# A change to a kernel

A Trainium2 kernel in raw Bass. Each change is traced through the code before it is run; then its result is given, and at the end why.

## The inputs

From the reference program:

~~~python
D_MODEL = 1024
BATCH = 1
SEQ = 128
DEPTH = 2
DEC_BATCH = 1
DEC_SEQ = 128
PAST_LEN = 128
GRID_W = 64
N_EVEN = (DEPTH + 1) // 2
N_ODD = DEPTH // 2
POOL_WINDOWS = (2, 4, 8, 16)
POOL_GROUPS = 4
POOL_GROUP_DIM = D_MODEL // 8
POOL_DIM = POOL_GROUPS * POOL_GROUP_DIM
HEAD_DIM = 64
N_Q_HEADS = (D_MODEL // 2) // HEAD_DIM
N_KV_HEADS = 2
Q_PER_KV = N_Q_HEADS // N_KV_HEADS
Q_DIM = N_Q_HEADS * HEAD_DIM
KV_DIM = N_KV_HEADS * HEAD_DIM
ATTN_WINDOW = 128
ATTN_BLOCK = 128
ATTN_SCALE = HEAD_DIM ** -0.5
ROPE_BASE = 10000.0
ROPE_AXIS_DIM = HEAD_DIM // 2
IN_AB = POOL_DIM + Q_DIM + 2 * KV_DIM
MIX_AB = POOL_DIM + Q_DIM
CONV_DIM = D_MODEL
CONV_WIDTH = 31
N_GROUPS = 4
EXPERTS_PER_GROUP = 4
N_EXPERTS = N_GROUPS * EXPERTS_PER_GROUP
TOP_K_IN_GROUP = 2
EXPERT_HIDDEN = D_MODEL // 2
EPS = 1e-6
NEG_BIG = -1e30
kernel_name = "hybrid_pool_swa_conformer_hmoe_dit_step"
~~~

The reference program's inputs, by name, type and shape:

~~~text
x_prompt: float32 [1, 128, 1024]
x_sample: float32 [1, 128, 1024]
cache_k: float32 [1, 1, 128, 2, 64]
cache_v: float32 [1, 1, 128, 2, 64]
c: float32 [1, 1024]
c_ctx: float32 [1024]
w_ada: float32 [2, 1024, 6144]
b_ada: float32 [2, 6144]
norm_mix_g: float32 [2, 1024]
norm_ffn_g: float32 [2, 1024]
w_in_ab: float32 [1, 1024, 1280]
pool_w: float32 [1, 4, 128, 128]
pool_scale: float32 [1, 512]
attn_sink: float32 [1, 8]
w_out_ab: float32 [1, 1024, 1024]
conv_w1: float32 [1, 1024, 2048]
conv_b1: float32 [1, 2048]
conv_dw: float32 [1, 31, 1024]
conv_dw_b: float32 [1, 1024]
conv_ln_g: float32 [1, 1024]
conv_ln_b: float32 [1, 1024]
conv_w2: float32 [1, 1024, 1024]
conv_b2: float32 [1, 1024]
router_grp: float32 [2, 1024, 4]
router_exp: float32 [2, 4, 1024, 4]
moe_w1: float32 [2, 16, 1024, 512]
moe_w3: float32 [2, 16, 1024, 512]
moe_w2: float32 [2, 16, 512, 1024]
final_g: float32 [1024]
~~~

## The kernel

This version passes the check below. Parts that the changes do not touch are left out, as marked.

~~~python
from contextlib import ExitStack
import numpy as np
import concourse.bass as bass
from concourse import mybir
from concourse.bass import IndirectOffsetOnAxis
P = 128
ALU = mybir.AluOpType
ACT = mybir.ActivationFunctionType
F32 = mybir.dt.float32
AX = mybir.AxisListType
D = 1024
DC = D // P
TG = 128
NT = 2 * TG
HD = 64
NH = 8
NE = 16
# ... lines 18 to 46 left out
PAIRS = NE // 2
CAP = 64
LIMITS = (CAP + 0.5, 2 * CAP + 0.5)
TW = 512
# ... lines 51 to 59 stand in the diff
def ada_keys(l, *parts):
    return [("ada", l, 2 * p + h) for p in parts for h in range(2)]
# ... lines 62 to 71 left out
ADA_MOST = max(len(keys) for keys in ADA_GROUPS)
# ... lines 73 to 78 left out
STREAM = weight_stream()
TILE = {key: n for n, key in enumerate(STREAM)}
SPARE, BENCH, BACK = SLOTS, SLOTS + 1, SLOTS + 2
def place_tiles():
# ... lines 83 to 85 left out
    slots, before, nxt = [], [], 0
    for n, key in enumerate(STREAM):
        expert = key[0] in ("w1", "w3", "w2")
        while True:
# ... lines 90 to 94 left out
            if slots[nxt] < BENCH or any(k[0] in ("w1", "w3", "w2") and k[1] == STREAM[nxt][1] for k in STREAM[n:]):
                free.append((slots[nxt], nxt))
            nxt += 1
        free.remove(fit[0])
        slots.append(fit[0][0])
        before.append(fit[0][1])
    turns = [slots[:n + 1].count(s) for n, s in enumerate(slots)]
    return slots, turns, before
SLOT, TURN, BEFORE = place_tiles()
# ... lines 104 to 110 stand in the diff
        def sem(name):
            return ctx.enter_context(nc.semaphore(name))
        ps = ctx.enter_context(nc.psum_tensor("ps", [P, 8, 512], F32))
        psx = ps[:, 0:4, :].rearrange("p b (h t) -> p (b h) t", h=2)
# ... lines 115 to 121 left out
        cst = sb("cst", [P, C_W])
# ... lines 123 to 164 left out
        work = sb("work", [P, 6144])
# ... lines 166 to 185 left out
        pick = [work[:, a * P:(a + 2) * P].rearrange("p (g j) -> p g j", g=2) for a in (0, 42)]
        pick_gate = work[:, 2 * P:4 * P].rearrange("p (g j) -> p g j", g=2)
        spread = work[:, 4 * P:6 * P]
        hsel = work[:, 6 * P:14 * P].rearrange("p (k j) -> p k j", k=DC)
        sil = work[:, 14 * P:18 * P]
        hid = work[:, 18 * P:22 * P]
        hidT = work[:, 22 * P:26 * P].rearrange("p (f j) -> p f j", f=FC)
        ysel = work[:, 26 * P:34 * P]
        hperm = work[:, 6 * P:22 * P].rearrange("p (k t) -> p k t", k=DC)
        gate_diag = work[:, 34 * P:38 * P].rearrange("p (n t) -> p n t", n=4)
        gatebc = work[:, 38 * P:42 * P].rearrange("p (u t) -> p u t", u=2)
        dense_act = [work[:, a * P:(a + 2) * P] for a in (34, 36, 44, 46)]
# ... lines 198 to 203 stand in the diff
        lg = sb("lg", [P, 2, 20])
# ... lines 205 to 211 stand in the diff
        rest = sb("rest", [P, 2, 2])
        over = sb("over", [P, PAIRS])
        path = sb("path", [P, PAIRS], mybir.dt.int32)
        ident = cst[:, C_ID:C_ID + P]
        rot = cst[:, C_ROT:C_ROT + P]
        cos = cst[:, C_COS:C_COS + P]
        sin = cst[:, C_SIN:C_SIN + P]
        sel = cst[:, C_SEL:C_SEL + 2 * ADA_MOST]
# ... lines 220 to 225 stand in the diff
        slot_full = [sem(f"slot_full{s}") for s in range(SLOTS + 3)]
        tiles_used = sem("tiles_used")
# ... lines 228 to 295 left out
        y_zeroed = sem("y_zeroed")
# ... lines 297 to 300 left out
        pick_ready = [sem(f"pick_ready_round{r}") for r in range(2)]
# ... lines 302 to 307 stand in the diff
        gather_done = [sem(f"gather_done_{r}") for r in ("round0", "round1", "again")]
# ... lines 309 to 316 left out
        ysel_done = [sem(f"ysel_done_round{r}") for r in range(2)]
        ysel_lo = [sem(f"ysel_lo_round{r}") for r in range(2)]
        ysel_hi = [sem(f"ysel_hi_round{r}") for r in range(2)]
        round_done = [sem(f"round_done{r}") for r in range(2)]
# ... lines 321 to 336 left out
        def place(n):
            return ring[:, SLOT[n], :] if SLOT[n] < SLOTS else (spare, bench, back)[SLOT[n] - SLOTS]
# ... lines 339 to 344 left out
        def used(eng, key):
            eng.wait_ge(tiles_used, TILE[key] + 1)
        def product(eng, done, kind, l, k):
            if k % 4 < 2:
                eng.wait_ge(done, k // 4 + 1)
            else:
                used(eng, (kind, l, k // 4))
        SOURCE = {
# ... lines 353 to 355 left out
            "cw1": lambda l, n: conv_w1[0, :, n * TW:(n + 1) * TW],
# ... lines 357 to 362 stand in the diff
        def _(sp):
            def load(key):
                n = TILE[key]
                src = SOURCE[key[0]](key[1], key[2])
                width = src.shape[1]
                dst = place(n)[:, 0:DC * width].rearrange("p (k n) -> p k n", k=DC)
                if BEFORE[n] is not None:
                    sp.wait_ge(tiles_used, BEFORE[n] + 1)
# ... lines 371 to 376 left out
            def load_experts(l):
# ... lines 378 to 383 left out
                for i in range(PAIRS):
                    for t in range(SLOTS):
                        n = first + SLOTS * i + t
                        if BEFORE[n] is not None:
                            sp.wait_ge(tiles_used, BEFORE[n] + 1)
# ... lines 389 to 407 left out
        def _(pe):
            def mm(out, lhsT, rhs, start=True, stop=True):
                return nc.tensor.matmul(out, lhsT, rhs, start=start, stop=stop, skip_group_check=True)
            def ada_rows(keys, j):
# ... lines 412 to 419 left out
                last.then_inc(tiles_used, 1)
# ... lines 421 to 477 left out
            def project(key, out, ready=None):
# ... lines 479 to 485 left out
                last.then_inc(tiles_used, 1)
# ... lines 487 to 497 left out
            last.then_inc(tiles_used, 1)
            pe.wait_ge(s_kv, 48)
            nc.tensor.transpose(ps[:, 4, NT + P:NT + 2 * P], cktok[:, :], ident).then_inc(qkv_done, 1)
# ... lines 501 to 503 left out
            mm(ps[:, 4, 0:P], rot, kT[:, 0, TG:NT]).then_inc(rot_done, 1)
# ... lines 505 to 553 left out
            for n in range(2):
# ... lines 555 to 566 left out
                last.then_inc(tiles_used, 1)
            norm_sums(1, DC // 2)
            def experts_of(l, i):
                return ([wtile((kind, l, 2 * i + u)) for u in range(2)] for kind in ("w1", "w3", "w2"))
            def tile_landed(l, i, j):
                landed(pe, STREAM[TILE["w1", l, 0] + SLOTS * i + j])
            def gather(which, i, half):
                for k in range(4 * half, 4 * half + 4):
                    for g in range(2):
# ... lines 576 to 581 stand in the diff
                                               hrows[:, k * P:(k + 1) * P], ident)
                last.then_inc(gather_done[0], 1)
            def locate(l, i, out):
                pe.wait_ge(picked[0], l * PAIRS + i + 1)
                for g in range(2):
                    last = mm(out, pick[i % 2][:, g, :], token[:, g:g + 1], g == 0, g == 1)
                last.then_inc(at_done, 1)
            def compact(l, i, r):
                n = i + l * PAIRS
                w1, w3, w2 = experts_of(l, i)
                ahead = r == 0 and i + 1 < PAIRS
                for w, bank, j in ((w1, 6, 0), (w3, 7, 2)):
# ... lines 594 to 598 left out
                    else:
                        pe.wait_ge(spread_ready[r], n + 1)
                    for k in range(DC):
                        if j == 0 and k == 4:
# ... lines 603 to 611 stand in the diff
                            last = mm(ps[c, bank, :], hsel[:, k, c], w[u][:, k, :], k == 0, k == DC - 1)
                        if k == 0 and j == 2 and r == 0:
                            pe.wait_ge(hid_done[r], n * 2 + 1)
                            pe.sem_inc(tiles_used, 2)
# ... lines 616 to 622 stand in the diff
                        pe.sem_inc(tiles_used, 2)
                    if f % 2 == 0:
                        pe.wait_ge(hid_ready[r], n * 2 + (f // 2 + 1))
                    last = nc.tensor.transpose(ps[:, 6 + f // 2, (f % 2) * P:(f % 2 + 1) * P],
                                               hid[:, f * P:(f + 1) * P], ident)
                    if f % 2:
# ... lines 629 to 635 stand in the diff
                    if ahead:
                        pe.wait_ge((hsel_lo, hsel_hi)[h][0], n + 2)
                    for f in range(FC):
                        if h == 0 and f % 2 == 0:
                            pe.wait_ge((hidT_lo[r], hidT_hi[r])[f // 2], n + 1)
                        for u in range(2):
# ... lines 642 to 648 stand in the diff
                    if m == 4:
# ... lines 650 to 656 stand in the diff
                n = i + l * PAIRS
                w1, w3, w2 = experts_of(l, i)
                pe.wait_ge(mod_taken, (6, 9)[l])
                pe.wait_ge(y_zeroed, l + 1)
                for k in range(DC):
                    for g in range(2):
                        at = (2 * k + g) % 4 * P
                        last = nc.tensor.transpose(ps[:, 4 + k // 2, at:at + P], htok[:, g, k * P:(k + 1) * P], ident)
# ... lines 665 to 667 left out
                mm(ps[:, 4, :], ones[:, :], gate_diag).then_inc(gatebc_done, 1)
                pe.wait_ge(gatebc_ready, n + 1)
                for u in range(2):
# ... lines 671 to 680 left out
                    for f in range(FC):
                        pe.wait_ge(dense_act_ready, n * 2 * FC + (FC * u + f + 1))
                        for m in range(DC):
                            last = mm(psx[:, m, :], w2[u][:, f, m * P:(m + 1) * P], dense_act[f],
                                      False, True)
                last.then_inc(round_done[1], 1)
# ... lines 687 to 692 stand in the diff
                        gather(1, i, 0)
                        gather(1, i, 1)
# ... lines 695 to 698 left out
                    with pe.Else():
# ... lines 700 to 703 left out
                        pe.sem_inc(ysel_done[1], 2)
                        pe.sem_inc(hid_done[1], 2)
                    pe.wait_ge(round_done[1], n + 1)
# ... lines 707 to 712 left out
            def moe(l, n):
# ... lines 714 to 734 left out
                mm(ps_rank[:, 2, :], ones[:, :], mask[:, 1, :], False, True).then_inc(rank_done, 1)
# ... lines 736 to 741 left out
                for i in range(PAIRS):
# ... lines 743 to 751 left out
                    pe.sem_inc(ysel_done[1], 2)
                    pe.sem_inc(hid_done[1], 2)
                    pe.sem_inc(round_done[1], 1)
# ... lines 755 to 762 left out
            for h in range(2):
# ... lines 764 to 778 left out
                pe.sem_inc(tiles_used, 2)
# ... lines 780 to 804 left out
            for n in range(2):
# ... lines 806 to 819 left out
                last.then_inc(tiles_used, 1)
# ... lines 821 to 843 left out
        def _(act):
# ... lines 845 to 847 left out
            act.dma_start(cst[:, :], shape_consts).then_inc(s_cst, 16)
# ... lines 849 to 872 left out
            def norm_act(n, shift, meanwhile=None, start=0):
# ... lines 874 to 877 left out
                nc.scalar.activation(root[:, :], ps_norm, ACT.Sqrt, bias=eps[:, 0:1],
                                     scale=1.0 / D).then_inc(root_ready, 1)
# ... lines 880 to 891 left out
            def take_part(keys):
# ... lines 893 to 896 left out
                nc.scalar.activation(part[:, n % 2, :], ps_part, ACT.Copy).then_inc(part_ready, 1)
# ... lines 898 to 904 left out
            nc.scalar.activation(apad[:, :, :, APAD:APAD + TG],
                                 psx[:, 0:4, :].rearrange("p c (g t) -> p c g t", g=2), ACT.Copy).then_inc(a_ready, 1)
            act.wait_ge(qkv_done, 1)
            nc.scalar.activation(kvctx[:, :], ps[:, 5, 0:2 * P], ACT.Copy).then_inc(kv_ready, 1)
            act.wait_ge(kv_ready, 1)
            act.dma_start(state_k[0, 0].rearrange("t h d -> t (h d)"), kvctx[:, 0:P]).then_inc(s_out, 16)
            act.dma_start(state_v[0, 0].rearrange("t h d -> t (h d)"), kvctx[:, P:2 * P]).then_inc(s_out, 16)
# ... lines 912 to 927 left out
            for b in (1, 3, 5):
                act.wait_ge(pt_done, b + 1)
                nc.scalar.activation(probsT[:, 4 * b:4 * b + 4, :], ps[:, b, :], ACT.Copy).then_inc(pt_ready, 1)
            act.wait_ge(pv_done, 1)
            nc.scalar.activation(mixT[:, 4:8, :], psx[:, 0:4, :], ACT.Copy).then_inc(mix_ready, 1)
            norm_act(1, (0, 24))
            take_part(ADA_ROOT[0])
            def take_low(which, count):
                act.wait_ge(gather_done[which], 2 * count + 1)
                nc.scalar.activation(hsel[:, 0:4, :], ps[:, 4, :].rearrange("p (k j) -> p k j", k=4),
                                     ACT.Copy).then_inc(hsel_lo[which], 1)
            def compact(l, i, r):
# ... lines 940 to 943 left out
                    take_low(0, n + 1)
# ... lines 945 to 952 stand in the diff
                for b in range(4):
                    last = nc.scalar.activation(hperm[:, 2 * b:2 * b + 2, :],
                                                ps[:, 4 + b, :].rearrange("p (k t) -> p k t", k=2), ACT.Copy)
# ... lines 956 to 963 left out
            def crowded(l, i):
                n = i + l * PAIRS
                with nc.body(f"act_crowded_{n}", parent=act_at[n], valid_engines=[mybir.EngineType.Activation]):
# ... lines 967 to 972 left out
                    with act.Else():
# ... lines 974 to 977 left out
                        act.sem_inc(ysel_lo[1], 1)
                    act.wait_ge(round_done[1], n + 1)
# ... lines 980 to 985 stand in the diff
                    nc.scalar.activation(htok[:, b // 2, :].rearrange("t (k p) -> t k p", k=DC)[:, :, rows],
                                         ps[:, b, :].rearrange("t (p k) -> t k p", k=DC),
                                         ACT.Copy).then_inc(htok_ready, 1)
                for b in range(4):
                    act.wait_ge(htok_ready, 4 * l + b + 1)
                    last = nc.scalar.activation(ps[:, b, :], cst[:, 0:512], ACT.Copy, scale=0.0)
                last.then_inc(y_zeroed, 1)
                act.wait_ge(gexp_in, l + 1)
                nc.scalar.activation(rs[:, 2:4, :], rs[:, 0:2, :], ACT.Exp).then_inc(gexp_out, 1)
                nc.scalar.activation(rg[:, 1], rg[:, 0], ACT.Exp).then_inc(gexp_out, 1)
                act.wait_ge(slot_ready, l + 1)
                take_low(0, l * PAIRS)
                for i in range(PAIRS):
# ... lines 999 to 1007 left out
                    act.sem_inc(ysel_lo[1], 1)
# ... lines 1009 to 1042 left out
            nc.scalar.activation(mean[:, :], ps[:, 0, 0:NT], ACT.Copy, scale=1.0 / D).then_inc(mean_ready, 1)
# ... lines 1044 to 1048 left out
            nc.scalar.activation(root[:, :], ps[:, 1, 0:NT], ACT.Sqrt, bias=eps[:, 0:1],
                                 scale=1.0 / D).then_inc(croot_ready, 1)
            for k in range(DC):
                act.wait_ge(cn_ready, k + 1)
                nc.scalar.activation(hT[:, k, :], conv[:, k, :], ACT.Silu, bias=vec[:, V_LNB + k:V_LNB + k + 1],
                                     scale=vec[:, V_LNG + k:V_LNG + k + 1]).then_inc(cs_ready, 1)
# ... lines 1055 to 1068 left out
            for b in range(3):
                act.wait_ge(out_t, b + 1)
                nc.scalar.activation(xtok[:, b // 2, (b % 2) * 512:(b % 2 + 1) * 512], ps[:, b, :],
                                     ACT.Copy).then_inc(out_ready[b // 2], 1)
# ... lines 1073 to 1079 left out
        def _(pool):
# ... lines 1081 to 1091 left out
            pool.dma_start(rows_dw[:, :], conv_dw[0, :, 0:D // 2]).then_inc(s_rows_dw, 16)
            whole = QUAD * (QUADS - 1)
            for j in range(QUAD):
                s = QUADS if j < TAPS - whole else QUADS - 1
                pool.dma_start(rows_q[0:s, :, j, :],
                               conv_dw[0, j:j + QUAD * (s - 1) + 1:QUAD, D // 2:D].rearrange(
# ... lines 1098 to 1100 left out
            pool.dma_start(poolw[:, :, :], pool_w[0].rearrange("g c d -> c g d")).then_inc(s_kv, 16)
            pool.sem_inc(small_issued, 1)
# ... lines 1103 to 1109 stand in the diff
            src, at = apad, 0
            for n in range(4):
# ... lines 1112 to 1114 left out
                nc.gpsimd.tensor_tensor(dst[:, n:4, :, 0:length], src[:, n:4, :, 0:length],
                                        src[:, n:4, :, step:step + length], ALU.add).then_inc(s_pool, 1)
                pool.wait_ge(s_pool, 3 * n + 1)
                lo = APAD - WINDOWS[n] // 2
                nc.gpsimd.tensor_tensor(mean4[:, :, :], dst[:, n, :, lo:lo + TG],
                                        icnt[:, n:n + 1, :].to_broadcast([P, 2, TG]), ALU.mult).then_inc(s_pool, 1)
                pool.wait_ge(s_pool, 3 * n + 2)
                last = nc.gpsimd.tensor_tensor(apad[:, n, :, APAD:APAD + TG], mean4[:, :, :],
                                               apad[:, n, :, APAD:APAD + TG], ALU.subtract).then_inc(s_pool, 1)
# ... lines 1124 to 1135 stand in the diff
                    nc.gpsimd.indirect_dma_start(hrows, None, hbuf[l], IndirectOffsetOnAxis(ap=row_at[:, 0:1], axis=0),
                                                 bounds_check=NT - 1, oob_is_err=False).then_inc(rows_in, 16)
            fetch_rows(0)
            pool.wait_ge(round_done[0], PAIRS)
            pool.wait_ge(s_out, 32)
            for u in ushift:
# ... lines 1142 to 1148 stand in the diff
            V = nc.vector
            def link(ins):
                chain[0] += 1
                ins.then_inc(s_dve, 1)
                dve.wait_ge(s_dve, chain[0])
# ... lines 1154 to 1186 left out
            for k in range(DC):
                dve.wait_ge(s_xt, k // 2 + 1)
                V.tensor_copy(xT[:, k, :], psx[:, k, :]).then_inc(x_ready, 1)
# ... lines 1190 to 1210 left out
            V.tensor_copy(qT, psx[:, 4:8, :]).then_inc(qraw_ready, 1)
# ... lines 1212 to 1225 left out
            V.tensor_tensor(qT[:, :, TG:NT], rt[:, 0:4, :], rt2[:, 0:4, :], ALU.add).then_inc(qk_ready, 1)
# ... lines 1227 to 1236 left out
            V.tensor_scalar(nmax[:, :, :], nmax[:, :, :], -1.0, None, ALU.mult).then_inc(nmax_ready, 1)
            dve.wait_ge(nmax_ready, 1)
            V.tensor_tensor(esink[:, :, :], nmax[:, :, :], sink[:, :].unsqueeze(1).to_broadcast([P, 2, NH]),
                            ALU.add).then_inc(nmax_ready, 1)
# ... lines 1241 to 1267 left out
            def wide(v, n=4):
                return v.unsqueeze(2).to_broadcast([P, 2, n])
            def route(l):
# ... lines 1271 to 1278 left out
                sel = rg[:, 3].unsqueeze(3).to_broadcast([P, 2, 4, 4])
# ... lines 1280 to 1291 left out
                V.tensor_tensor(mask[:, :, :].rearrange("p g (a e) -> p g a e", a=4), sel,
                                rg[:, 11].unsqueeze(2).to_broadcast([P, 2, 4, 4]), ALU.mult).then_inc(mask_ready, 1)
# ... lines 1294 to 1296 left out
                link(V.scalar_tensor_tensor(out=slot[:, :, 0:NE], in0=ps_rank[:, 0:2, :], scalar=1.0,
                                            in1=mask[:, :, :], op0=ALU.add, op1=ALU.mult))
                V.tensor_scalar(slot[:, :, 0:NE], slot[:, :, 0:NE], -1.0, None, ALU.add)
                link(V.tensor_reduce(crowd[:, :], ps_rank[:, 2, :].rearrange("p (i u) -> p i u", u=2), AX.X, ALU.max))
                link(V.tensor_scalar(over[:, :], crowd[:, :], LIMITS[1], None, ALU.is_gt))
                V.scalar_tensor_tensor(out=path[:, :], in0=crowd[:, :], scalar=LIMITS[0], in1=over[:, :],
                                       op0=ALU.is_gt, op1=ALU.add).then_inc(slot_ready, 1)
# ... lines 1304 to 1309 stand in the diff
                link(V.tensor_tensor(t0, t0, gsum, ALU.mult))
                link(V.reciprocal(t0, t0))
                link(V.tensor_tensor(rs[:, 9], rs[:, 2], t0, ALU.mult))
                link(V.tensor_tensor(rs[:, 10], rs[:, 3], t0, ALU.mult))
# ... lines 1314 to 1320 stand in the diff
            def take_at(l, i, found):
                q = i - 1 + l * FETCHED
                dve.wait_ge(at_done, q + 1)
                dve.wait_ge(rows_in, 16 * q)
                V.tensor_scalar(row_at[:, :], found, float(NOWHERE), None, ALU.add).then_inc(at_ready, 1)
            def choose_pick(l, i, r, chosen):
                shape = [P, 2, 2, CAP]
                e = slice(2 * i, 2 * i + 2)
                V.tensor_tensor(pick[i % 2].rearrange("p g (u j) -> p g u j", u=2),
                                iota[:, r * CAP:(r + 1) * CAP].unsqueeze(1).unsqueeze(1).to_broadcast(shape),
                                slot[:, :, e].unsqueeze(3).to_broadcast(shape), ALU.is_equal).then_inc(chosen[0], 1)
                dve.wait_ge(chosen[0], chosen[1])
            def choose_gate(i, done):
                shape = [P, 2, 2, CAP]
                e = slice(2 * i, 2 * i + 2)
                V.tensor_tensor(pick_gate.rearrange("p g (u j) -> p g u j", u=2),
                                pick[i % 2].rearrange("p g (u j) -> p g u j", u=2),
                                gate[:, :, e].unsqueeze(3).to_broadcast(shape), ALU.mult).then_inc(done, 1)
# ... lines 1339 to 1341 left out
            def take_high(which, count):
# ... lines 1343 to 1352 stand in the diff
                elif i + 1 < PAIRS:
                    choose_gate(i + 1, pick_ready[0])
# ... lines 1355 to 1360 stand in the diff
                    f = slice(2 * h, 2 * h + 2)
                    V.tensor_tensor(hid[:, h * 2 * P:(h + 1) * 2 * P].rearrange("s (f p) -> s f p", f=2),
# ... lines 1363 to 1375 stand in the diff
                                                   scalar=CAP - 0.5, in1=gate[:, :, 2 * i:2 * i + 2],
                                                   op0=ALU.is_gt, op1=ALU.mult)
# ... lines 1378 to 1380 left out
                V.tensor_tensor(gate_diag.rearrange("p (u g) t -> p u g t", u=2),
                                ident.unsqueeze(1).unsqueeze(1).to_broadcast(shape),
                                rest[:, :, :].rearrange("p g u -> p u g").unsqueeze(
                                    3).to_broadcast(shape), ALU.mult).then_inc(gdiag_ready, 1)
# ... lines 1385 to 1388 left out
                for u in range(2):
                    for m in range(FC):
                        turn = FC * u + m + 1
                        dve.wait_ge(dense_sil_ready, n * 2 * FC + turn)
                        V.tensor_tensor(dense_act[m], dense_act[m], gatebc[:, u, :],
                                        ALU.mult).then_inc(gated, 1)
                        dve.wait_ge(gated, n * 2 * FC + turn)
                        V.tensor_tensor(dense_act[m], dense_act[m], ps[:, 4 + m, NT:2 * NT],
                                        ALU.mult).then_inc(dense_act_ready, 1)
            def crowded(l, i):
                n = i + l * PAIRS
                with nc.body(f"dve_crowded_{n}", parent=dve_at[n], valid_engines=[mybir.EngineType.DVE]):
# ... lines 1401 to 1411 left out
                    with dve.Else():
# ... lines 1413 to 1417 left out
                        dve.sem_inc(spread_ready[1], 1)
# ... lines 1419 to 1421 left out
                        dve.sem_inc(ysel_hi[1], 1)
                    dve.wait_ge(round_done[1], n + 1)
                    take_high(2, n)
                    dve.br(f"dve_round_{n}")
            def experts(l):
# ... lines 1427 to 1433 left out
                for i in range(PAIRS):
# ... lines 1435 to 1443 left out
                    dve.sem_inc(spread_ready[1], 1)
# ... lines 1445 to 1448 left out
                    dve.sem_inc(ysel_hi[1], 1)
# ... lines 1450 to 1454 left out
                    dve.br(f"dve_round_{n}")
# ... lines 1456 to 1462 stand in the diff
            norm_dve(2, lambda k, g: gain[:, 1, 0, k, g:g + 1])
            V.memset(upad[:, :, :, 0:HALF], 0.0)
            link(V.memset(upad[:, :, :, HALF + TG:UL], 0.0))
            def quad_taps(j, a, b):
                shape = [P, QUADS, P // QUAD]
                for c in range(a, b):
                    last = V.tensor_tensor(qtap[j][c], quad_id.unsqueeze(1).to_broadcast(shape),
                                           dwq[:, j, c, :].unsqueeze(2).to_broadcast(shape), ALU.mult)
# ... lines 1471 to 1474 left out
            def glu(m):
                dve.wait_ge(sig_ready, m + 1)
                gates = sq[:, m, :].rearrange("p (g t) -> p g t", g=2)
                V.scalar_tensor_tensor(out=upad[:, m, :, HALF:HALF + TG] if m < TAP_CHUNKS else gates,
                                       in0=ps[:, m % 6, 0:NT].rearrange("p (g t) -> p g t", g=2),
                                       scalar=vec[:, V_CB1 + m:V_CB1 + m + 1], in1=gates,
                                       op0=ALU.add, op1=ALU.mult).then_inc(u_ready, 1)
            count = [0]
            upto = [0] * TAP_CHUNKS
            def tap(k, t):
                if t == 0:
                    dve.wait_ge(u_ready, k + 1)
                    V.tensor_scalar(cv[k], upad[:, k, :, 0:TG], dw[:, k, 0:1], vec[:, V_DWB + k:V_DWB + k + 1],
                                    ALU.mult, ALU.add).then_inc(tap_done, 1)
                else:
                    dve.wait_ge(tap_done, upto[k])
                    V.scalar_tensor_tensor(out=cv[k], in0=upad[:, k, :, t:t + TG], scalar=dw[:, k, t:t + 1],
                                           in1=cv[k], op0=ALU.mult, op1=ALU.add).then_inc(tap_done, 1)
# ... lines 1493 to 1510 left out
            for k in range(DC):
                V.tensor_tensor(conv[:, k, :], conv[:, k, :], rstd[:, :], ALU.mult).then_inc(cn_ready, 1)
# ... lines 1513 to 1520 left out
            for g in range(2):
                t = slice(g * TG, (g + 1) * TG)
                link(V.reciprocal(rstd[:, t], root[:, t]))
                for k in range(DC):
                    V.scalar_tensor_tensor(out=hT[:, k, t], in0=xT[:, k, t], scalar=vec[:, V_FIN + k:V_FIN + k + 1],
                                           in1=rstd[:, t], op0=ALU.mult, op1=ALU.mult).then_inc(hpre_ready, 1)
# ... lines 1527 to 1534 left out
def shape_constants():
    t = np.zeros((P, C_W), np.float32)
    t[:, C_ID:C_ID + P] = np.eye(P, dtype=np.float32)
    axis, half = HD // 2, HD // 4
# ... lines 1539 to 1545 left out
    tok = np.arange(TG)
# ... lines 1547 to 1554 left out
    t[:, C_IOTA:C_IOTA + 2 * CAP] = np.arange(2 * CAP, dtype=np.float32)
    t[:, C_FIRST:C_FIRST + 4] = (4.0, 3.0, 2.0, 1.0)
    t[:, C_UPPER:C_UPPER + P] = np.triu(np.ones((P, P), np.float32), 1)
# ... lines 1558 to 1563 stand in the diff
        t[:, C_CNT + w * P:C_CNT + (w + 1) * P] = (1.0 / count).astype(np.float32)
    return t
INPUTS = ("x_prompt", "x_sample", "cache_k", "cache_v", "c", "c_ctx", "w_ada", "b_ada", "norm_mix_g",
          "norm_ffn_g", "w_in_ab", "pool_w", "pool_scale", "attn_sink", "w_out_ab", "conv_w1", "conv_b1",
          "conv_dw", "conv_dw_b", "conv_ln_g", "conv_ln_b", "conv_w2", "conv_b2", "router_grp", "router_exp",
          "moe_w1", "moe_w3", "moe_w2", "final_g")
OUTPUTS = (("y_prompt", (1, TG, D)), ("y_sample", (1, TG, D)), ("state_k", (1, 1, TG, 2, HD)),
           ("state_v", (1, 1, TG, 2, HD)))
def kernel(**inputs):
# ... lines 1573 to 1575 left out
    arrays, args = {}, []
    for name in INPUTS:
        a = np.ascontiguousarray(inputs[name])
        arrays[f"in_{name}"] = a
        args.append(nc.dram_tensor(f"in_{name}", a.shape, mybir.dt.from_np(a.dtype), kind="ExternalInput").ap())
# ... lines 1581 to 1586 stand in the diff
    result = run_bass_kernel_spmd(nc, [arrays], core_ids=[0])
    return tuple(result.results[0][f"out_{name}"] for name, _ in OUTPUTS)
~~~

## The check

Each version is built for the chip and then run in the instruction-level simulator with its race detector on. The run must end, and the outputs must be finite and agree with the reference within bounds. A version can fail by a data race, a semaphore race, a deadlock, NaN or inf, wrong values, a read of memory that it has not written, or a refusal by the build. The simulator fills memory that was never written with NaN and refuses most reads of bytes that still belong to an earlier tile. The race detector takes semaphore waits and drains, with what follows from them, as order. Queue order serves between TensorE's matmuls and transposes, except in the row-tile case below; on another engine it does not order a compute instruction's write after an earlier compute instruction's read, whatever the distance. It also counts as data races, when nothing orders them, two engines on one PSUM bank and 32-partition quadrant, reads included; two matmuls from different row tiles of one tiling mode into one bank and quadrant; and two Pool instructions in which different Q7 cores both read or both write the same 16 partitions, the cores being counted from each operand's start partition. A wait on an engine's compute instruction covers its earlier compute instructions. Most reads of SBUF or PSUM bytes last written under another tensor's name are refused, padding included.

## Change 1, to the kernel above

~~~diff
--- before.py
+++ after.py
@@ -51,9 +51,13 @@
 C_ID, C_ROT, C_COS, C_SIN, C_CNT, C_SEL, C_IOTA, C_UPPER, C_FIRST, C_QUAD = (
     0, 128, 256, 384, 512, 1024, 1036, 1164, 1292, 1296)
 C_TOKEN = 1296 + P // QUAD
-C_W = C_TOKEN + 2
+C_ROW = C_TOKEN + 2
+C_W = C_ROW + 2
 NOWHERE = 2 * NT
 FETCHED = NE // 2 - 1
+ROWS = 2 * NT
+NO_ROW = 2 * ROWS
+SENT = 6
 V_NMIX, V_NFFN, V_FIN, V_CB1, V_DWB, V_LNG, V_LNB, V_CB2, V_PSC, V_CCTX, V_C = (
     0, 16, 32, 40, 56, 64, 72, 80, 88, 92, 100)
 V_ROWS = 108
@@ -104,7 +108,7 @@
 def backbone(nc, x_prompt, x_sample, cache_k, cache_v, c, c_ctx, w_ada, b_ada, norm_mix_g, norm_ffn_g,
              w_in_ab, pool_w, pool_scale, attn_sink, w_out_ab, conv_w1, conv_b1, conv_dw, conv_dw_b,
              conv_ln_g, conv_ln_b, conv_w2, conv_b2, router_grp, router_exp, moe_w1, moe_w3, moe_w2,
-             final_g, shape_consts, hbuf, y_prompt, y_sample, state_k, state_v):
+             final_g, shape_consts, hbuf, yrows, y_prompt, y_sample, state_k, state_v):
     with ExitStack() as ctx:
         def sb(name, shape, dt=F32):
             return ctx.enter_context(nc.sbuf_tensor(name, shape, dt))
@@ -198,6 +202,7 @@
         htok = xtok
         hrows = part[:, :, :].rearrange("p n c -> p (n c)")
         row_at = sb("row_at", [P, 1], mybir.dt.int32)
+        zero = work[:, 6144 - NT:6144]
         eps = sb("eps", [P, 1])
         early = sb("early", [P, 1])
         mean4 = sb("mean4", [P, 2, TG])
@@ -205,7 +210,10 @@
         r1 = sb("r1", [P, 2, 16])
         rg = sb("rg", [P, 12, 2, 4])
         rs = sb("rs", [P, 12, 2])
-        gate = sb("gate", [P, 2, NE + 2])
+        send = sb("send", [P, 2, 2, NE])
+        target, gate = send[:, :, 0, :], send[:, :, 1, :]
+        row_gate = sb("row_gate", [P, 1])
+        sent_at = [sb(f"sent_at{n}", [P, 1], mybir.dt.int32) for n in range(2)]
         slot = sb("slot", [P, 2, NE + 2])
         mask = sb("mask", [P, 2, NE])
         crowd = sb("crowd", [P, PAIRS])
@@ -220,6 +228,7 @@
         first = cst[:, C_FIRST:C_FIRST + 4]
         quad_id = cst[:, C_QUAD:C_QUAD + P // QUAD]
         token = cst[:, C_TOKEN:C_TOKEN + 2]
+        token_row = cst[:, C_ROW:C_ROW + 2]
         iota = cst[:, C_IOTA:C_IOTA + 2 * CAP]
         upper = cst[:, C_UPPER:C_UPPER + P]
         icnt = cst[:, C_CNT:C_CNT + 4 * P].rearrange("p (w t) -> p w t", w=4)
@@ -302,6 +311,11 @@
         spread_done = [sem(f"spread_done_round{r}") for r in range(2)]
         spread_ready = [sem(f"spread_ready_round{r}") for r in range(2)]
         h_stored = sem("h_stored")
+        zero_ready = sem("zero_ready")
+        s_zero = sem("s_zero")
+        y_sent = sem("y_sent")
+        y_back = [sem(f"y_back{g}") for g in range(2)]
+        y_summed = sem("y_summed")
         at_done = sem("at_done")
         at_ready = sem("at_ready")
         rows_in = sem("rows_in")
@@ -357,6 +371,13 @@
             "cw2": lambda l, n: conv_w2[0, :, n * TW:(n + 1) * TW],
         }
         LAST_IN = ("in", 0, 2)
+        LAST_FREE = ("w3", 1, 2 * SENT + 1)
+        back_rows = place(TILE[LAST_FREE]).rearrange("p (c g d) -> p c g d", c=2, g=2)
+        def is_sent(l, i, r):
+            return l == 1 and r == 0 and i < SENT
+        def ysel_count(l, i, r):
+            n = i + l * PAIRS
+            return 2 * n - (min(i, SENT) if l == 1 and r == 0 else 0)
         pe_at, act_at, dve_at = {}, {}, {}
         block = ctx.enter_context(nc.Block())
         @block.sync
@@ -576,6 +597,11 @@
                         last = mm(ps[:, 4 + half, (k % 4) * P:(k % 4 + 1) * P],
                                   htok[:, g, k * P:(k + 1) * P], pick[i % 2][:, g, :], g == 0, g == 1)
                 last.then_inc(gather_done[which], 1)
+            def add_sent(g):
+                pe.wait_ge(y_zeroed, 2)
+                pe.wait_ge(y_summed, g + 1)
+                for m in range(DC):
+                    mm(psx[:, m, g * TG:(g + 1) * TG], back_rows[:, 0, g, m * P:(m + 1) * P], ident, False, True)
             def turn_rows(half):
                 for k in range(4 * half, 4 * half + 4):
                     last = nc.tensor.transpose(ps[:, 4 + half, (k % 4) * P:(k % 4 + 1) * P],
@@ -603,9 +629,14 @@
                             pe.wait_ge(hsel_hi[r], n + 1)
                             pe.wait_ge(pick_ready[r], n + 1)
                             for g in range(2):
-                                last = nc.tensor.transpose(ps[:, 7, g * TG:(g + 1) * TG], pick_gate[:, g, :], ident)
+                                if is_sent(l, i, r):
+                                    last = mm(ps[:, 7, 0:4].rearrange("p (s u) -> p s u", s=2), pick[i % 2][:, g, :],
+                                              send[:, g, :, 2 * i:2 * i + 2], g == 0, g == 1)
+                                else:
+                                    last = nc.tensor.transpose(ps[:, 7, g * TG:(g + 1) * TG], pick_gate[:, g, :], ident)
                             last.then_inc(spread_done[r], 1)
                         if j == 2 and k == 4 and r == 0 and i + 2 < PAIRS:
+                            pe.wait_ge(ysel_hi[0], n)
                             locate(l, i + 2, ps[:, 5, 0:1])
                         for u in range(2):
                             c = slice(CAP * u, CAP * u + CAP)
@@ -616,7 +647,10 @@
                     last.then_inc(hid_done[r], 1)
                 if ahead:
                     pe.wait_ge(rows_in, 16 * (i + l * FETCHED + 1))
+                    pe.wait_ge(ysel_lo[0], n)
                     turn_rows(0)
+                elif r == 0 and l == 1:
+                    add_sent(0)
                 for f in range(FC):
                     if f == 2 and r == 0:
                         pe.wait_ge(hid_done[r], n * 2 + 2)
@@ -629,7 +663,10 @@
                         last.then_inc(turn_done[r], 1)
                 if ahead:
                     pe.wait_ge(at_ready, min(i + 2, FETCHED) + l * FETCHED)
+                    pe.wait_ge(ysel_hi[0], n)
                     turn_rows(1)
+                elif r == 0 and l == 1:
+                    add_sent(1)
                 tile_landed(l, i, 4)
                 tile_landed(l, i, 5)
                 for h in range(2):
@@ -642,7 +679,12 @@
                             c = slice(CAP * u, CAP * u + CAP)
                             last = mm(ps[c, 4 + h, :], hidT[:, f, c], w2[u][:, f, h * 512:(h + 1) * 512],
                                       f == 0, f == FC - 1)
-                    last.then_inc(ysel_done[r], 1)
+                    if h == 0 or not is_sent(l, i, r):
+                        last.then_inc(ysel_done[r], 1)
+                    else:
+                        last.then_inc(tiles_used, 2)
+                if is_sent(l, i, r):
+                    return
                 pe.wait_ge(y_zeroed, l + 1)
                 pe.wait_ge(ysel_lo[r], n + 1)
                 for m in range(DC):
@@ -650,7 +692,7 @@
                         pe.wait_ge(ysel_hi[r], n + 1)
                     last = mm(psx[:, m, :], ysel[:, m * P:(m + 1) * P], spread, False, True)
                     if m == 0 and r == 0:
-                        pe.wait_ge(ysel_done[r], n * 2 + 2)
+                        pe.wait_ge(ysel_done[r], ysel_count(l, i, r) + 2)
                         pe.sem_inc(tiles_used, 2)
                 last.then_inc(round_done[r], 1)
             def beyond(l, i):
@@ -687,6 +729,8 @@
             def crowded(l, i):
                 n = i + l * PAIRS
                 with nc.body(f"pe_crowded_{n}", parent=pe_at[n], valid_engines=[mybir.EngineType.PE]):
+                    pe.wait_ge(ysel_lo[0], n)
+                    pe.wait_ge(ysel_hi[0], n)
                     way = pe.value_load(path[0:1, i:i + 1], min_val=0, max_val=2)
                     with pe.If(way == 1):
                         pe.wait_ge(picked[1], n + 1)
@@ -945,8 +989,15 @@
                 act.wait_ge(turn_done[r], n * 2 + 1)
                 nc.scalar.activation(hidT[:, 0:2, :], ps[:, 6, 0:2 * P].rearrange("p (f j) -> p f j", f=2),
                                      ACT.Copy).then_inc(hidT_lo[r], 1)
-                act.wait_ge(ysel_done[r], n * 2 + 1)
-                nc.scalar.activation(ysel[:, 0:512], ps[:, 4, :], ACT.Copy).then_inc(ysel_lo[r], 1)
+                act.wait_ge(ysel_done[r], ysel_count(l, i, r) + 1)
+                if l == 1:
+                    act.wait_ge(y_sent, 16 * min(i, SENT))
+                if is_sent(l, i, r):
+                    act.wait_ge(spread_ready[0], n + 1)
+                    nc.scalar.activation(ysel[:, 0:512], ps[:, 4, :], ACT.Identity,
+                                         scale=row_gate[:, 0:1]).then_inc(ysel_lo[r], 1)
+                else:
+                    nc.scalar.activation(ysel[:, 0:512], ps[:, 4, :], ACT.Copy).then_inc(ysel_lo[r], 1)
             def beyond(l, i):
                 n = i + l * PAIRS
                 act.wait_ge(hperm_done, n + 1)
@@ -980,6 +1031,8 @@
                     take_low(2, n)
                     act.br(f"act_round_{n}")
             def moe_act(l):
+                if l == 1:
+                    act.wait_ge(s_zero, 16)
                 for b in range(4):
                     act.wait_ge(htok_done, 4 * l + b + 1)
                     rows = slice((b % 2) * 64, (b % 2 + 1) * 64)
@@ -1103,7 +1156,6 @@
             nc.gpsimd.memset(csil[:, :, :], 0.0).then_inc(s_fill, 1)
             nc.gpsimd.memset(ones[:, :], 1.0)
             nc.gpsimd.memset(eps[:, :], EPS)
-            nc.gpsimd.memset(gate[:, :, :], 0.0)
             nc.gpsimd.memset(slot[:, :, :], -1.0).then_inc(s_fill, 1)
             nc.gpsimd.memset(apad[:, :, :, :], 0.0).then_inc(s_fill, 1)
             pool.wait_ge(a_ready, 1)
@@ -1124,12 +1176,22 @@
                 pool.wait_ge(s_pool, 3 * n + 3)
                 src = dst
             pool.sem_inc(pooled_ready, 1)
+            def send_rows(i):
+                n = i + PAIRS
+                pool.wait_ge(ysel_lo[0], n + 1)
+                pool.wait_ge(ysel_hi[0], n + 1)
+                nc.gpsimd.indirect_dma_start(yrows, IndirectOffsetOnAxis(ap=sent_at[i % 2][:, 0:1], axis=0), ysel, None,
+                                             bounds_check=ROWS - 1, oob_is_err=False).then_inc(y_sent, 16)
             def fetch_rows(l):
                 for g in range(2):
                     pool.wait_ge(htok_ready, 4 * l + 2 * g + 2)
                     pool.dma_start(hbuf[l][g * TG:(g + 1) * TG, :], htok[:, g, :]).then_inc(h_stored, 16)
                 pool.wait_ge(h_stored, 32 * (l + 1))
-                for i in range(1, PAIRS):
+                for i in range(1, PAIRS + 1 if l else PAIRS):
+                    if l == 1 and 2 <= i < SENT + 2:
+                        send_rows(i - 2)
+                    if i == PAIRS:
+                        break
                     q = i - 1 + l * FETCHED
                     pool.wait_ge(at_ready, q + 1)
                     pool.wait_ge(gather_done[0], 2 * (i + l * PAIRS))
@@ -1142,7 +1204,19 @@
                 nc.gpsimd.memset(u[:, :, :, 0:HALF], 0.0)
                 last = nc.gpsimd.memset(u[:, :, :, HALF + TG - QUAD + 1:QL], 0.0)
             last.then_inc(pads_ready, 1)
+            pool.wait_ge(round_done[0], PAIRS)
+            nc.gpsimd.memset(zero, 0.0).then_inc(zero_ready, 1)
+            pool.wait_ge(zero_ready, 1)
+            pool.dma_start(yrows.rearrange("(p k) (j n) -> p (k j) n", p=P, n=NT),
+                           zero.unsqueeze(1).to_broadcast([P, 4 * ROWS // P, NT])).then_inc(s_zero, 16)
+            pool.wait_ge(s_zero, 16)
             fetch_rows(1)
+            used(pool, LAST_FREE)
+            pool.wait_ge(y_sent, 16 * SENT)
+            for g in range(2):
+                for c in range(2):
+                    a = c * NT + g * TG
+                    pool.dma_start(back_rows[:, c, g, :], yrows[a:a + TG, :]).then_inc(y_back[g], 16)
         @block.vector
         def _(dve):
             chain = [0]
@@ -1304,6 +1378,11 @@
                 dve.wait_ge(slot_ready, l + 1)
                 choose_pick(l, 0, 0, (picked[0], l * PAIRS + 1))
                 choose_pick(l, 1, 0, (picked[0], l * PAIRS + 2))
+                if l == 1:
+                    link(V.tensor_tensor(target.rearrange("p g (a e) -> p g a e", a=4), sel,
+                                         rg[:, 9].unsqueeze(2).to_broadcast([P, 2, 4, 4]), ALU.mult))
+                    link(V.scalar_tensor_tensor(out=target, in0=target, scalar=float(NT), in1=wide(token_row, NE),
+                                                op0=ALU.mult, op1=ALU.add))
                 dve.wait_ge(gexp_out, 2 * l + 2)
                 link(V.tensor_reduce(gsum, rg[:, 1], AX.X, ALU.add))
                 link(V.tensor_tensor(t0, rs[:, 2], rs[:, 3], ALU.add))
@@ -1314,7 +1393,7 @@
                 link(V.tensor_tensor(rg[:, 7], rg[:, 7], wide(rs[:, 9]), ALU.mult))
                 link(V.tensor_tensor(rg[:, 9], rg[:, 9], wide(rs[:, 10]), ALU.mult))
                 link(V.tensor_tensor(rg[:, 10], rg[:, 7], rg[:, 9], ALU.add))
-                link(V.tensor_tensor(gate[:, :, 0:NE].rearrange("p g (a e) -> p g a e", a=4), sel,
+                link(V.tensor_tensor(gate.rearrange("p g (a e) -> p g a e", a=4), sel,
                                      rg[:, 10].unsqueeze(2).to_broadcast([P, 2, 4, 4]), ALU.mult))
                 choose_gate(0, pick_ready[0])
                 take_at(l, 1, ps[:, 7, NT:NT + 1])
@@ -1343,10 +1422,27 @@
                 dve.wait_ge(gather_done[which], 2 * count + 2)
                 V.tensor_copy(hsel[:, 4:8, :], ps[:, 5, :].rearrange("p (k j) -> p k j", k=4)).then_inc(
                     hsel_hi[which], 1)
+            def sum_sent(g):
+                dve.wait_ge(y_back[g], 32)
+                V.tensor_tensor(back_rows[:, 0, g, :], back_rows[:, 0, g, :], back_rows[:, 1, g, :],
+                                ALU.add).then_inc(y_summed, 1)
             def compact(l, i, r):
                 n = i + l * PAIRS
                 dve.wait_ge(spread_done[r], n + 1)
-                V.tensor_copy(spread, ps[:, 7, 0:NT]).then_inc(spread_ready[r], 1)
+                if is_sent(l, i, r):
+                    dve.wait_ge(ysel_lo[0], n)
+                    dve.wait_ge(ysel_hi[0], n)
+                    if i > 1:
+                        dve.wait_ge(y_sent, 16 * (i - 1))
+                    for u in range(2):
+                        j = slice(CAP * u, CAP * u + CAP)
+                        V.tensor_scalar(sent_at[i % 2][j, :], ps[j, 7, u:u + 1], float(NO_ROW), None, ALU.add)
+                    for u in range(2):
+                        j = slice(CAP * u, CAP * u + CAP)
+                        last = V.tensor_copy(row_gate[j, :], ps[j, 7, 2 + u:3 + u])
+                    last.then_inc(spread_ready[r], 1)
+                else:
+                    V.tensor_copy(spread, ps[:, 7, 0:NT]).then_inc(spread_ready[r], 1)
                 if r:
                     dve.wait_ge(pick_ready[1], n + 1)
                     choose(l, i, 0, (picked_back, n + 1), pick_back)
@@ -1355,6 +1451,8 @@
                     if i + 2 < PAIRS:
                         choose_pick(l, i + 2, 0, (picked[0], l * PAIRS + i + 3))
                         take_at(l, i + 2, ps[:, 5, 0:1])
+                if l == 1 and r == 0 and i == PAIRS - 1:
+                    sum_sent(0)
                 dve.wait_ge(sil_ready[r], n + 1)
                 dve.wait_ge(hid_done[r], n * 2 + 2)
                 for h in range(2):
@@ -1363,13 +1461,23 @@
                                     sil.rearrange("s (p f) -> s f p", f=FC)[:, f, :],
                                     ps[:, 7, :].rearrange("s (p f) -> s f p", f=FC)[:, f, :],
                                     ALU.mult).then_inc(hid_ready[r], 1)
+                if l == 1 and r == 0 and i == PAIRS - 1:
+                    sum_sent(1)
                 dve.wait_ge(turn_done[r], n * 2 + 2)
                 V.tensor_copy(hidT[:, 2:4, :], ps[:, 7, 0:2 * P].rearrange("p (f j) -> p f j", f=2)).then_inc(
                     hidT_hi[r], 1)
                 if r == 0 and i + 1 < PAIRS:
                     take_high(0, n + 1)
-                dve.wait_ge(ysel_done[r], n * 2 + 2)
-                V.tensor_copy(ysel[:, 512:1024], ps[:, 5, :]).then_inc(ysel_hi[r], 1)
+                if l == 1:
+                    dve.wait_ge(y_sent, 16 * min(i, SENT))
+                if is_sent(l, i, r):
+                    used(dve, ("w2", l, 2 * i + 1))
+                    dve.wait_ge(spread_ready[0], n + 1)
+                    V.tensor_scalar(ysel[:, 512:1024], ps[:, 5, :], row_gate[:, 0:1], None,
+                                    ALU.mult).then_inc(ysel_hi[r], 1)
+                else:
+                    dve.wait_ge(ysel_done[r], ysel_count(l, i, r) + 2)
+                    V.tensor_copy(ysel[:, 512:1024], ps[:, 5, :]).then_inc(ysel_hi[r], 1)
             def beyond(l, i):
                 n = i + l * PAIRS
                 link_rest = V.scalar_tensor_tensor(out=rest[:, :, :], in0=slot[:, :, 2 * i:2 * i + 2],
@@ -1456,7 +1564,7 @@
                     nc.switch_bb(f"dve_round_{n}", parent=dve_at[n])
                     dve.wait_ge(pick_back, n + 1)
                     compact(l, i, 0)
-                dve.wait_ge(round_done[0], (l + 1) * PAIRS)
+                dve.wait_ge(round_done[0], (l + 1) * PAIRS - l * SENT)
             route(0)
             experts(0)
             residual(2, psx, 0, 5, lambda k: None)
@@ -1558,6 +1666,7 @@
     t[:, C_QUAD:C_QUAD + P // QUAD] = np.tile(np.eye(P // QUAD, dtype=np.float32), (QUAD, 1))
     for g in range(2):
         t[:, C_TOKEN + g] = g * TG + tok - NOWHERE
+        t[:, C_ROW + g] = g * TG + tok - NO_ROW
     for w, size in enumerate(WINDOWS):
         lo, hi = size // 2, size - size // 2 - 1
         count = np.clip(tok + hi + 1, 0, TG) - np.clip(tok - lo, 0, TG)
@@ -1581,6 +1690,7 @@
     arrays["in_shape_consts"] = shape_constants()
     args.append(nc.dram_tensor("in_shape_consts", (P, C_W), F32, kind="ExternalInput").ap())
     args.append([nc.dram_tensor(f"hbuf{l}", (NT, D), F32, kind="Internal").ap() for l in range(2)])
+    args.append(nc.dram_tensor("yrows", (ROWS, D), F32, kind="Internal").ap())
     for name, shape in OUTPUTS:
         args.append(nc.dram_tensor(f"out_{name}", shape, F32, kind="ExternalOutput").ap())
     backbone(nc, *args)
~~~

### Trace

1. Diff, hunk by hunk.
 - Constants: C_W grows by 2; ROWS=512, NO_ROW=1024, SENT=6; DRAM `yrows` [512,1024].
 - SBUF: `zero` = work columns 5888..6143; `send` holds `target` and `gate`; `row_gate`, two `sent_at`.
 - Semaphores: `zero_ready`, `s_zero`, `y_sent`, `y_back`, `y_summed`.
 - `back_rows` is the ring place of ("w3",1,13); `ysel_count` renumbers `ysel_done`.
 - PE: `add_sent`; a 4-column product into bank 7; new `ysel_lo`/`ysel_hi` waits before banks 4 and 5; early return from a sent pair.
 - ACT and DVE: scale `ysel` by `row_gate`. Pool: zeroing, scatter, read-back. The memset of `gate` goes. DVE's final `round_done` count falls.

2. Target values. In `route(1)`, `target` = sel·rg[:,9]·256 + (g·128+tok−1024), before `rg[:,9]` is multiplied by `rs[:,10]`. At that point it appears to be the second choice's indicator; the lines that form it are left out. The product through `pick` gives row−1024 for a filled slot and 0 for an empty one; adding 1024 gives 0..511, or 1024. `bounds_check=ROWS - 1` skips 1024. Two experts of one pair that share a token have different ranks, so no row repeats within one scatter.

3. Bank 7 product. Output columns (s u): targets at 0,1, gates at 2,3. Slot (u,j) is partition 64u+j, and DVE reads `ps[j, 7, u:u+1]` and `2 + u` there, matching. PE waits `pick_ready[r]`, which `choose_gate` raises after the linked writes of `target` and `gate`. `choose_pick(i+2)` overwrites that `pick` only after DVE's wait on `spread_done` n+1. PE's next write of bank 7 waits `spread_ready`, attached to the last of the four DVE reads.

4. Is the removed memset of `gate` missed? It carried no increment, so `s_fill` counts stand. `route` writes all 16 columns in both layers, and the printed readers slice 2i..2i+2 at most to 16.

5. `sent_at` and `row_gate`. For i=2 DVE waits `y_sent` 16: send 0, which read `sent_at[0]`, is over. For i=5 it waits 64: sends 0..3. `row_gate` is rewritten after `ysel_lo[0]` and `ysel_hi[0]` reach n, so both readers of pair i−1 are done. ACT and DVE wait `spread_ready[0]` before reading it. A per-partition [P,1] scale is legal on ACT.

6. `ysel_done` counts. Layer 0 leaves 16. Layer 1: i=0 waits 17 and gets it from h=0 alone; i=1 waits 18−1+1=18; i=6 waits 28−6+1=23 and 24; i=7 waits 25 and 26. The sent total of six agrees. Round 1 keeps 2n, matching `pe.sem_inc(ysel_done[1], 2)`.

7. `tiles_used`. For a sent pair, `last.then_inc(tiles_used, 2)` replaces the increment within the combine, so six per pair remain. `used(dve, ("w2", l, 2 * i + 1))` is then met after the last h=1 matmul, assuming the stream order w1,w3,w2 that `experts_of` and the landed indices suggest. The following `sem_inc` comes only after a wait on `hid_done` of a later PE instruction, so increments stay in order. Is an increment of 2 on a matmul legal? The Trainium skill gives 1 for compute semaphores in its constraint list but does not say that 2 is refused; this stays a small risk.

8. Banks 4 and 5 after the early return. PE no longer waits for pair i's copies itself. Next pair: `locate` into bank 5 follows `pe.wait_ge(ysel_hi[0], n)`; `turn_rows(0)` into bank 4 follows `ysel_lo[0], n`; `turn_rows(1)` follows `ysel_hi[0], n`; `crowded` waits both. For i=6 `locate` is skipped but the turns wait. For i=7 pair 6 was not sent, so its combine already waited.

9. `ysel` against the scatter. ACT and DVE of pair i wait `y_sent` 16·min(i,6), also in round 1. The scatter waits both halves of its own pair. Thus sends are serial: send 1 needs the `ysel` writes that waited for send 0. `yrows` writes are ordered too, the zero fill by `s_zero`.

10. Deadlock? Pool loop i sends i−2, then fetches pair i. Fetch 2 waits `ysel` of pair 0; it is needed at `turn_rows` and at `take_at(3)`, both in compact(1). Loop 7 sends 5, then fetches 7; trip 8 breaks. Send i−1 needs fetch i issued, which needs pair i−1 turned in compact(i−2) and `take_at(i)` from the same compact. No cycle. `take_at(i+2)` waits the fetch of pair i+1, behind send i−1 only, whose copies are over by then.

11. Read-back. Pool waits `used(LAST_FREE)` and `y_sent` 96. Does pair 7's load take that slot? There are SLOTS+3 = 9 places, six tiles a pair. Reused first-in first-out, tiles 42..47 take those of 33..38; tile 39 is w3 13, the first left alone. The choice lines are left out, but the count fits the name. Its 4096 columns equal 2·2·1024.

12. Pair 7. DVE `sum_sent(0)` precedes its wait on `hid_done`, `sum_sent(1)` follows `hid_ready`; PE's `add_sent(0)` and `(1)` follow those matmuls and transposes. PE's block cannot hold up what DVE needs. `add_sent` transposes by identity without start onto psx, after `y_zeroed` 2 and pair 6's combine: the combine has set the written bits, so it adds. `round_done[0]` ends at 8+2 = 16−6.

13. `zero`. It aliases `dense_act[3]`. PE's layer 0 reads precede `round_done[0]` 8, which Pool waits; ACT waits `s_zero` before layer 1's expert phase. Whether conv scratch in work reaches the last 256 columns is in left-out lines. The fill counts 16·256 per partition, equal to 4·1024.

14. Space grows by some hundred bytes per partition. Weighing: nothing printed breaks. The riskiest access is the reuse of banks 4 and 5 after the early return, closed by `pe.wait_ge(ysel_lo[0], n)` and its twin. Unseen scratch aliases and the increment of 2 remain. The forecast is a pass.

Verdict before the run: it passes the check (chance of passing: 77 in 100).

### Result

The version passed the check. It also gave the right result on a Trainium2 chip.

## Why change 1 passed

A near version failed with a semaphore race:

~~~text
SemaphoreRace: Activation (I-10030) waits for semaphore $223 ysel_done_round0 >= 17, which can be met by PE (I-2574) (incremented it to 17) and also by PE (I-2584) (incremented it to 18): on hardware the wait may pass after either.
~~~

From that version to this one:

~~~diff
--- before.py
+++ after.py
@@ -376,4 +376,7 @@
         def is_sent(l, i, r):
             return l == 1 and r == 0 and i < SENT
+        def ysel_count(l, i, r):
+            n = i + l * PAIRS
+            return 2 * n - (min(i, SENT) if l == 1 and r == 0 else 0)
         pe_at, act_at, dve_at = {}, {}, {}
         block = ctx.enter_context(nc.Block())
@@ -682,6 +685,4 @@
                         last.then_inc(tiles_used, 2)
                 if is_sent(l, i, r):
-                    pe.sem_inc(ysel_done[r], 1)
-                    pe.sem_inc(round_done[r], 1)
                     return
                 pe.wait_ge(y_zeroed, l + 1)
@@ -692,5 +693,5 @@
                     last = mm(psx[:, m, :], ysel[:, m * P:(m + 1) * P], spread, False, True)
                     if m == 0 and r == 0:
-                        pe.wait_ge(ysel_done[r], n * 2 + 2)
+                        pe.wait_ge(ysel_done[r], ysel_count(l, i, r) + 2)
                         pe.sem_inc(tiles_used, 2)
                 last.then_inc(round_done[r], 1)
@@ -989,5 +990,5 @@
                 nc.scalar.activation(hidT[:, 0:2, :], ps[:, 6, 0:2 * P].rearrange("p (f j) -> p f j", f=2),
                                      ACT.Copy).then_inc(hidT_lo[r], 1)
-                act.wait_ge(ysel_done[r], n * 2 + 1)
+                act.wait_ge(ysel_done[r], ysel_count(l, i, r) + 1)
                 if l == 1:
                     act.wait_ge(y_sent, 16 * min(i, SENT))
@@ -1476,5 +1477,5 @@
                                     ALU.mult).then_inc(ysel_hi[r], 1)
                 else:
-                    dve.wait_ge(ysel_done[r], n * 2 + 2)
+                    dve.wait_ge(ysel_done[r], ysel_count(l, i, r) + 2)
                     V.tensor_copy(ysel[:, 512:1024], ps[:, 5, :]).then_inc(ysel_hi[r], 1)
             def beyond(l, i):
@@ -1564,5 +1565,5 @@
                     dve.wait_ge(pick_back, n + 1)
                     compact(l, i, 0)
-                dve.wait_ge(round_done[0], (l + 1) * PAIRS)
+                dve.wait_ge(round_done[0], (l + 1) * PAIRS - l * SENT)
             route(0)
             experts(0)
~~~

The easiest place to break was the bookkeeping of `ysel_done[0]` for a sent pair. Only the h=0 product of such a pair raises it, because h=1 raises `tiles_used` by 2 instead. The near version topped the count up with `pe.sem_inc(ysel_done[r], 1)`.

That increment belongs to no matmul. The Trainium skill's PSUM page says a sequencer-only increment waits for earlier instructions to be dispatched, not completed. So it can land before the h=0 matmul's own increment, and ACT's wait for 17 at pair 0 of layer 1 (2·8 + 1) could pass with bank 4 unfinished. The message shows this: 17 can be met by I-2574 and also by I-2584, likely the h=0 matmul and the `sem_inc`; it does not name the lines.

The passing version drops the top-up and subtracts the missing increments: `return 2 * n - (min(i, SENT) if l == 1 and r == 0 else 0)`. Each step then comes from a matmul. Layer 0 leaves 16, the sent pairs wait for 17 to 22, pair 6 for 23 and 24, pair 7 for 25 and 26. The deciding rule is the message's (one wait, which can also be met by an increment ordered neither after it nor after the one it counted), with the skill page giving the chip's reason.

The trace in hindsight. The forecast was right. Step 6 decided it: it recounted 17, 18, 23 to 26 and said h=0 alone supplies 17. It did not say that a separate `sem_inc` in that place would race, and the last step named banks 4 and 5 as riskiest instead.



The result settles step 7's doubt over `last.then_inc(tiles_used, 2)`: build, simulator and chip accept it. Steps 2, 11 and 13 rested on left-out lines (how `rg[:, 9]` is formed, the slot choice, scratch in `work`), and step 7 on the assumed stream order.

To carry over. When a branch drops one of a semaphore's increments from an engine instruction, check whether the count is made up by a separate `sem_inc` that may land before the earlier matmul's increment, or by lowering every later threshold.
